# A change to a kernel

A Trainium2 kernel in Tile. Each change is traced through the code before it is run; then its result is given, and at the end why.

## The inputs

From the reference program:

~~~python
D_MODEL = 1024
BATCH = 1
SEQ = 256
DEPTH = 2
D_MIX = D_MODEL
HEAD_DIM = 64
DIFF_HEADS = D_MIX // 256
DIFF_QK_DIM = HEAD_DIM
DIFF_V_DIM = 2 * HEAD_DIM
DSA_HEADS = D_MIX // 256
DSA_DIM = HEAD_DIM
IDX_HEADS = D_MIX // 128
IDX_DIM = HEAD_DIM
FOX_HEADS = D_MIX // 256
FOX_DIM = HEAD_DIM
DIFF_WIDTH = DIFF_HEADS * DIFF_V_DIM
DSA_WIDTH = DSA_HEADS * DSA_DIM
FOX_WIDTH = FOX_HEADS * FOX_DIM
DSA_TOPK_MAX = 256
Q_BLOCK = 128
ROPE_THETA = 10000.0
LN_EPS = 1e-5
SUBLN_EPS = 1e-5
NEG_INF = -1e30
DEEPNORM_ALPHA = (2 * DEPTH) ** 0.25
DEEPNORM_BETA = (8 * DEPTH) ** -0.25
IDX_WEIGHT_SCALE = (IDX_HEADS * IDX_DIM) ** -0.5
VALUE_COLS = ('diff_v', 'dsa_v', 'fox_v')
IN_WIDTH = sum(n for _, n in IN_SPLITS)
CTX_LEN = 256
GRID_W = 64
EPS = 1e-6
D_CONV = 512
CONV_WIDTH = 31
GLA_HEADS = 4
GLA_DK = 64
GLA_DV = 128
GLA_QK = GLA_HEADS * GLA_DK
GLA_V = GLA_HEADS * GLA_DV
GLA_RANK = 16
GLA_GATE_NORM = 16.0
GLA_CHUNK = 64
ATT_HEADS = 8
ATT_KV_HEADS = 2
ATT_HD = 64
def setup_inputs(seed=0):
    out = dict(first_inputs(seed))
    for name, value in second_inputs(seed + 1).items():
        if name != "x":
            out[name + "_2"] = value
    return out
def setup_inputs(seed=0):
    import zlib
    import numpy as np
    out = dict(_drawn_inputs(seed))
    spreads = {}
    factors = {'b_f': 64.0,
     'lam_q1': 4.398,
     'lam_k1': 4.757,
     'lam_q2': 5.287,
     'g_subln': 8.0,
     'norm_g_2': 8.0,
     'b_mod_2': 6.679,
     'b_in_2': 8.0,
     'conv_dw_b_2': 8.0,
     'conv_ln_g_2': 8.0,
     'conv_ln_b_2': 8.0,
     'gla_b_gate_2': 8.0,
     'gla_norm_g_2': 8.0,
     'q_norm_g_2': 8.0,
     'k_norm_g_2': 8.0}
    for name, (base, spread) in spreads.items():
        noise = np.random.default_rng([zlib.crc32(name.encode()), seed]).standard_normal(out[name].shape)
        drawn = base * np.exp(spread * noise) if base else spread * noise
        out[name] = jnp.asarray(drawn.astype(out[name].dtype))
    for name, factor in factors.items():
        out[name] = (out[name] * factor).astype(out[name].dtype)
    return out
~~~

## The kernel

This version passes the check below. Parts that the changes do not touch are left out, as marked.

~~~python
import math
from contextlib import ExitStack
import numpy as np
import concourse.bass as bass
import concourse.tile as tile
from concourse import mybir
from concourse._compat import with_exitstack
F32 = mybir.dt.float32
F32R = mybir.dt.float32r
BF = mybir.dt.bfloat16
I32 = mybir.dt.int32
AF = mybir.ActivationFunctionType
OP = mybir.AluOpType
AX = mybir.AxisListType
PSUM = bass.MemoryType.PSUM
D = 1024
S = 256
KB = 8
NEG = -1e30
LOW = -3e38
ALPHA = 4 ** 0.25
KN = (5, 3, 4, 5, 2, 12, 6, 5, 4)
LOOK = (4, 2)
STEPS = ('A B ix0 E ix1 C ff ds0 ds1 D lam df0 df1 F G fo0 fo1 H h0 h1 I i0 i1', 'A B m1 ix0 E m2 ix1 C m3 ff ds0 ds1 D m4 lam df0 df1 F G m5 fo0 fo1 H h0 h1 I i0 i1')
_A = 'dsa_q dsa_k idx_k dsa_v idx_w fox_f'.split()
SPL1 = dict(diff_q=(0, 512), diff_k=(512, 512), diff_v=(1024, 512), dsa_q=(1536, 256), dsa_k=(1792, 64),
            dsa_v=(1856, 64), idx_q=(1920, 512), idx_k=(2432, 64), idx_w=(2496, 8), fox_q=(2504, 256),
            fox_k=(2760, 256), fox_v=(3016, 256), fox_f=(3272, 4), gate=(3276, 1024))
def units1():
    c = lambda *ns: [SPL1[n] for n in ns]
    u = {}
    for key, cols in (('A', c(*_A)), ('B', c('idx_q')), ('C', c('diff_q')), ('D', c('diff_k')), ('E', c('diff_v')),
                      ('H', [(3276, 512)]), ('I', [(3788, 512)])):
        u[key] = [(f'{key}{j}', 2 * j, 2, cols) for j in range(4)]
    u['F'] = [(f'F{2 * i + m}', 0, 8, [(SPL1[n][0] + 128 * m, 128)])
              for i, n in enumerate(('fox_q', 'fox_k')) for m in range(2)]
    u['G'] = [(f'G{j}', 4 * j, 4, c('fox_v')) for j in range(2)]
    return [e for st in STEPS[0].split() if st in u for e in u[st]]
def units1o():
    return [(f'O{c}{j}', 2 * j, 2, [(512 * c, 512)]) for c in range(2) for j in range(4)]
def ncols(cols):
    return sum(n for _, n in cols)
def pack(w, units):
    parts = []
    for _, k0, kk, cols in units:
        blk = w.reshape(-1, 128, w.shape[1])[k0:k0 + kk]
        blk = np.concatenate([blk[:, :, a:a + n] for a, n in cols], axis=2)
        parts.append(np.ascontiguousarray(blk.transpose(1, 0, 2)).reshape(-1))
    return np.concatenate(parts)
def unit_table(prefix, units, base):
    t = []
    for key, _, kk, cols in units:
# ... lines 53 to 56 left out
def bc(ap, shape):
    return ap.to_broadcast(shape)
class Ctx:
    pass
class WStream:
    def __init__(self, g, table, ahead_dma, ahead_split, f32):
        self.g, self.table = g, table
        self.idx = {t[0]: i for i, t in enumerate(table)}
# ... lines 65 to 69 left out
    def _dma(self):
# ... lines 71 to 74 left out
        t = g.sp.tile([128, kk * n], F32, name=f'wr_{key}', tag='wraw', bufs=g.RAW)
# ... lines 76 to 79 left out
    def _split(self):
# ... lines 81 to 85 left out
        wh = g.sp.tile([128, kk * n], F32R, name=f'wh_{key}', tag='wh', bufs=g.WB)
        wl = g.sp.tile([128, kk * n], F32R, name=f'wl_{key}', tag='wl', bufs=g.WB)
        g.nc.scalar.copy(wh, r)
# ... lines 89 to 117 left out
    for _ in range(3):
# ... lines 119 to 125 left out
def split_out(g, hi, lo, src, scale=1.0, scalar_ap=None):
    nc = g.nc
    sc = scalar_ap if scalar_ap is not None else scale
    nc.scalar.activation(hi, src, AF.Copy if scalar_ap is None else AF.Identity, scale=sc)
    return nc.vector.scalar_tensor_tensor(lo, src, sc, hi.bitcast(F32), op0=OP.mult, op1=OP.subtract)
def softmax_rows(g, ps, nh, K, scale, name):
    nc = g.nc
    mx = g.sp.tile([128, nh], F32, name=name + 'mx', tag='mx', bufs=6)
    nc.vector.tensor_reduce(mx, ps, axis=AX.X, op=OP.max)
    nb = g.sp.tile([128, nh], F32, name=name + 'nb', tag='nb', bufs=6)
    nc.vector.tensor_scalar(nb, mx, -scale, None, op0=OP.mult)
    return nb
def block1(g, l, xTh, xTl, xtok, W, last, extra=lambda c: None, pre_out=lambda: None, hold=None, each=lambda tb: None):
    nc, sp, pp = g.nc, g.sp, g.pp
    li = 0.8 - 0.6 * math.exp(-0.3 * l)
    P = lambda n: g.par(f'{n}{l}')
    idf, idb, msk = g.idf, g.idb, g.causal
    tbs = [slice(0, 128), slice(128, 256)]
    def gemm(key, n, post, nch=4, seq=False, fill=None):
        ps = [pp.tile([128, 512], F32, name=f'g{l}{key}{tb}', tag='gm', bufs=g.GM) for tb in range(2)]
        def part(tb, js):
            for j in js:
                wh, wl = W.get(f'{l}{key}{j}')
                nk = wh.shape[1]
# ... lines 150 to 156 left out
        for tb in range(2):
# ... lines 158 to 170 left out
        ps = pp.tile([128, 4, 128], F32, name=name + 'tp', tag='at', bufs=g.AT)
# ... lines 172 to 196 left out
        pt = pp.tile([128, 4, 128], F32, name=f'at{l}{tb}', tag='at', bufs=g.AT)
# ... lines 198 to 206 left out
    def idx_scores(tb):
        K = 128 * (tb + 1)
# ... lines 209 to 212 left out
        for hs in [range(p + o, p + o + 2 * hpb, 2) for o in range(0, 8, 2 * hpb) for p in range(2)]:
            ps = pp.tile([128, hpb, K], F32, name=f'is{l}{tb}{hs[0]}', tag='at', bufs=g.AT)
# ... lines 215 to 243 left out
    def attend(tb, nh, score, v_of, width, name, out):
        K = 128 * (tb + 1)
        nk = tb + 1
        sums = sp.tile([128, nh], F32, name=name + 'su', tag='su', bufs=4)
        po = pp.tile([128, nh, width], F32, name=name + 'po', tag='at', bufs=g.AT)
        for hs in (range(0, nh, 2), range(1, nh, 2)):
            n, h0 = len(hs), hs[0]
            ps = pp.tile([128, n, K], F32, name=f'{name}s{h0}', tag='at', bufs=g.AT)
            for j, h in enumerate(hs):
                score(ps[:, j, :], h, K)
            nb = softmax_rows(g, ps, n, K, 0.125, f'{name}{h0}')
            e = g.te([128, n, K], f'{name}e{h0}')
            for j, h in enumerate(hs):
                nc.scalar.activation(e[:, j, :], ps[:, j, :], AF.Exp, bias=nb[:, j:j + 1], scale=0.125,
                                     accum_out=sums[:, h:h + 1])
            pT = pp.tile([128, n, nk, 128], F32, name=f'{name}t{h0}', tag='at', bufs=g.AT)
# ... lines 260 to 262 left out
            eT = g.te([128, n, nk, 128], f'{name}T{h0}')
# ... lines 264 to 269 left out
        nc.tensor.matmul(ps, idb, msk, start=False, stop=True)
    def dsa(tb, sel):
# ... lines 272 to 275 left out
        def out(po, sums):
            rc = sp.tile([128, 4], F32, name=f'drc{l}{tb}', tag='rc', bufs=4)
# ... lines 278 to 286 left out
    def scalars():
# ... lines 288 to 293 left out
        le = sp.tile([128, 2], F32, name=f'le{l}', tag='le', bufs=1)
# ... lines 295 to 301 left out
    def diff(tb, nlam):
        K, nk = 128 * (tb + 1), tb + 1
        po = pp.tile([128, 4, 128], F32, name=f'dfo{l}{tb}', tag='at', bufs=g.AT)
        sums = sp.tile([128, 4, 2], F32, name=f'dfs{l}{tb}', tag='dfs', bufs=2)
        rcs = sp.tile([128, 4, 2], F32, name=f'dfr{l}{tb}', tag='dfr', bufs=2)
        hpg = 512 // K
        for h0 in range(0, 4, hpg):
            es, nbs = [], []
            for m in range(2):
                r = slice(64 * m, 64 * m + 64)
                ps = pp.tile([128, hpg, K], F32, name=f'df{l}{tb}{h0}{m}', tag='at', bufs=g.AT)
# ... lines 313 to 317 left out
                nb = softmax_rows(g, ps, hpg, K, 0.125, f'df{l}{tb}{h0}{m}')
                e = g.te([128, hpg, K], f'dfe{l}{tb}{h0}{m}')
                for j in range(hpg):
                    nc.scalar.activation(e[:, j, :], ps[:, j, :], AF.Exp, bias=nb[:, j:j + 1], scale=0.125,
                                         accum_out=sums[:, h0 + j, m:m + 1])
# ... lines 323 to 325 left out
            pT = pp.tile([128, hpg, nk, 128], F32, name=f'dft{l}{tb}{h0}', tag='at', bufs=g.AT)
# ... lines 327 to 333 left out
            eT = g.te([128, hpg, nk, 128], f'dfT{l}{tb}{h0}')
# ... lines 335 to 369 left out
        ps = pp.tile([4, 256], F32, name=f'fc{l}', tag='at', bufs=g.AT)
# ... lines 371 to 374 left out
    def fox(tb):
# ... lines 376 to 381 left out
        def out(po, sums):
            rc = sp.tile([128, 4], F32, name=f'frc{l}{tb}', tag='rc', bufs=4)
# ... lines 384 to 394 left out
            ps = pp.tile([128, 512], F32, name=f'gF{l}{i}', tag='gm', bufs=g.GM)
# ... lines 396 to 400 left out
        nc.scalar.activation(tg, ps, AF.Tanh, scale=0.5)
# ... lines 402 to 405 left out
        pt = pp.tile([128, 4, 128], F32, name=f'mt{l}{c}{tb}', tag='at', bufs=g.AT)
# ... lines 407 to 433 left out
    for st in STEPS[l].split():
# ... lines 435 to 452 left out
    def norm(tb):
        y = mixed[:, tb, :]
        nm = sp.tile([128, 1], F32, name=f'nm{l}{tb}', tag='nm', bufs=2)
# ... lines 456 to 458 left out
        nc.scalar.activation(sq, y, AF.Square, bias=nm, accum_out=ss)
        r = rsqrt(g, ss, 1, 1.0 / 1024, 1e-5, f'ln{l}{tb}')
        for c in range(2):
            cs = slice(512 * c, 512 * c + 512)
            nc.vector.tensor_scalar(y[:, cs], y[:, cs], nm, r, op0=OP.add, op1=OP.mult)
            pt = pp.tile([128, 4, 128], F32, name=f'yt{l}{tb}{c}', tag='at', bufs=g.AT)
# ... lines 465 to 467 left out
            if last:
                for i in range(4):
                    k = 4 * c + i
                    nc.scalar.activation(nxT[:, k, tbs[tb]], pt[:, i, :], AF.Identity, scale=lg[:, k:k + 1],
                                         bias=lb[:, k:k + 1])
# ... lines 473 to 489 left out
    def out_add(ps, c, tb):
        cs = slice(512 * c, 512 * c + 512)
        nc.vector.scalar_tensor_tensor(mixed[:, tb, cs], xtok[:, tb, cs], ALPHA, ps, op0=OP.mult, op1=OP.add,
                                       accum_out=s2[tb][:, c:c + 1])
    pss = [pp.tile([128, 512], F32, name=f'go{l}{tb}0', tag='gm', bufs=g.GM) for tb in range(2)]
    for j in range(4):
        for tb in range(2):
            out_mm(pss[tb], 0, [j], tb)
    for tb in range(2):
        out_add(pss[tb], 0, tb)
    for tb in range(2):
        ps = pp.tile([128, 512], F32, name=f'go{l}{tb}1', tag='gm', bufs=g.GM)
# ... lines 502 to 504 left out
    for tb in range(2):
# ... lines 506 to 521 left out
def units_in2():
# ... lines 523 to 528 left out
    akv = [O2['ak'], (O2['lf'][0], 32), O2['av']]
# ... lines 530 to 551 left out
TAPS = (3, 5)
TAPG = 5
def mod_unit(g, l, W, c, whole=False):
    nc, sp, pp = g.nc, g.sp, g.pp
    n = 2 if whole else 4
    ps = pp.tile([n, 512], F32, name=f'mod{l}{c}', tag='gm', bufs=g.GM)
# ... lines 558 to 571 left out
    pt = pp.tile([128, 4, 2], F32, name=f'modt{l}{c}', tag='at', bufs=g.AT)
    for i in range(4):
        nc.tensor.matmul(pt[:, i, :], r[:, 128 * i:128 * i + 128], g.idf[0:2, 0:2] if whole else g.sel4, start=True, stop=True)
    nc.vector.tensor_add(g.mod[l][:, 4 * c:4 * c + 4, :], pt,
                         g.bmod[l][:, 4 * c:4 * c + 4, None].to_broadcast([128, 4, 2]))
    if c in (2, 3):
        k = slice(4 * (c - 2), 4 * (c - 2) + 4)
        nc.vector.scalar_tensor_tensor(g.modA[l][:, k], g.mod[l][:, 4 * c:4 * c + 4, :], 1.0,
                                       g.ng[l][:, k, None].to_broadcast([128, 4, 2]), op0=OP.add, op1=OP.mult)
def norm_prep(g, l, seqs, hT, a, n):
    nc, sp, pp = g.nc, g.sp, g.pp
    nm = f'np{l}{seqs[0][1]}{a}'
    nb, ns = n // 128, len(seqs)
    ss = pp.tile([128, ns * nb], F32, name=nm + 'ss', tag='at', bufs=g.AT)
    nk = 512 // n
    for j, (sT, w) in enumerate(seqs):
        pr = g.t2([128, 2, 256], f'{nm}pr{j}')
        for i in range(8 // nk):
            q = g.t2([128, nk, n], f'{nm}q{j}{i}')
            nc.scalar.activation(q, sT[:, nk * i:nk * i + nk, a:a + n], AF.Square)
# ... lines 592 to 597 left out
            if nk == 4:
                nc.vector.tensor_add(q[:, 2], q[:, 2], q[:, 3])
                nc.vector.tensor_add(p, p, q[:, 2])
        for b in range(nb):
            c = nb * j + b
            for i in range(2):
                nc.tensor.matmul(ss[:, c:c + 1], pr[:, i, 128 * b:128 * b + 128], g.ones[:, 0:1], start=i == 0, stop=i == 1)
    y = rsqrt(g, ss, ns * nb, 1.0 / 1024, 1e-6, nm)
    rb = pp.tile([128, ns * n], F32, name=nm + 'rb', tag='at', bufs=g.AT)
    for c in range(ns * nb):
        nc.tensor.matmul(rb[:, 128 * c:128 * c + 128], y[:, c:c + 1].to_broadcast([128, 128]), g.idf, start=True, stop=True)
    for j, (sT, w) in enumerate(seqs):
        ts = slice(256 * w + a, 256 * w + a + n)
        for k in range(0, 8, nk):
            x = g.t2([128, nk, n], f'{nm}x{j}{k}')
            for i in range(nk):
                sh = g.mod[l][:, k + i, w:w + 1]
                hh, hl = (t[(k + i) // 4][:, (k + i) % 4, ts] for t in hT)
                nc.vector.scalar_tensor_tensor(x[:, i], sT[:, k + i, a:a + n], g.modA[l][:, k + i, w:w + 1],
                                               rb[:, n * j:n * j + n], op0=OP.mult, op1=OP.mult)
                nc.scalar.activation(hh, x[:, i], AF.Identity, bias=sh)
                nc.vector.scalar_tensor_tensor(hl, x[:, i], sh, hh.bitcast(F32), op0=OP.add, op1=OP.subtract)
def new_hT(g, l):
    return [[g.k8([128, 4, 512], f'hT{s}{i}_{l}', F32R) for i in range(2)] for s in 'hl']
def block2(g, l, hT, res_of, W, out=None, fill=lambda i: None):
    nc, sp, pp = g.nc, g.sp, g.pp
    full = l == 0
    T0, NT = (0, 512) if full else (256, 256)
    TB = range(4) if full else range(2, 4)
    tks = slice(T0, 512)
    idf = g.idf
    b_all, hb = g.bin[l], g.hbin[l]
    blk = lambda n, i: slice(BLK[n] + i, BLK[n] + i + 1)
    t2 = lambda nm, w=512, dt=F32: g.t2([128, w], f'{nm}_{l}', dt)
    k8 = lambda nm, sh, dt=F32: g.k8(sh, f'{nm}_{l}', dt)
    tgt = lambda nm: sp.tile([128, NT], F32, name=f'{nm}_{l}', tag='tg', bufs=4)
    hTh, hTl = hT
    def fm(key, ts=tks):
        wh, wl = W.get(f'{l}{key}')
        n = ts.stop - ts.start
        ps = pp.tile([128, 512], F32, name=f'f{l}{key}', tag='gm', bufs=g.GM)
        for k in range(8):
            mm3(nc, ps[:, :n], wh[:, k], wl[:, k], hTh[k // 4][:, k % 4, ts], hTl[k // 4][:, k % 4, ts], k == 0, k == 7)
        return ps[:, :n]
    def tm(key, nch, tbs, n, post, seq=False):
        ps = {tb: pp.tile([128, 512], F32, name=f't{l}{key}{tb}', tag='gm', bufs=g.GM) for tb in tbs}
        def part(tb, js):
            c = slice(128 * tb, 128 * tb + 128)
            for j in js:
                wh, wl = W.get(f'{l}{key}{j}')
                for kk in range(wh.shape[1]):
# ... lines 649 to 651 left out
        h = 0 if seq else nch // 2
        for j in range(h):
            for tb in tbs:
                part(tb, [j])
        for tb in tbs:
            part(tb, range(h, nch))
            post(ps[tb][:, :n], tb)
    def row(nm, n, parts=128):
        t = sp.tile([parts, n], F32, name=f'{nm}_{l}', tag='row', bufs=g.ROW)
# ... lines 661 to 672 stand in the diff
        nc.scalar.activation(sq, src, AF.Square)
        nc.vector.tensor_reduce(ss, sq.rearrange("p (h d) -> p h d", d=64), axis=AX.X, op=OP.add)
    def rope2(x, nh, tb, which, nm):
        cos, sin = g.rope2[l][:, which, 0, tb], g.rope2[l][:, which, 1, tb]
        t = t2(nm + 'rt', 64 * nh)
        v5 = lambda a: a.rearrange("p (h a f d) -> p h a f d", a=2, f=2, d=16)
        s4 = sin.rearrange("p (a f d) -> p a f d", a=2, f=2)
        for f in range(2):
            nc.vector.tensor_mul(v5(t)[:, :, :, f, :], v5(x)[:, :, :, 1 - f, :],
                                 s4[:, None, :, f, :].to_broadcast([128, nh, 2, 16]))
        x3 = x.rearrange("p (h d) -> p h d", d=64)
        nc.vector.tensor_mul(x3, x3, cos[:, None, :].to_broadcast([128, nh, 64]))
        nc.vector.tensor_add(x, x, t)
    def gain(x, nh, which):
        x3 = x.rearrange("p (h d) -> p h d", d=64)
        nc.vector.tensor_mul(x3, x3, g.qkg[l][:, which, None, :].to_broadcast([128, nh, 64]))
    kss = sp.tile([128, 8], F32, name=f'kss{l}', tag='kss', bufs=1)
    kbs = []
# ... lines 691 to 697 stand in the diff
        nc.scalar.copy(lrT[0:32, 128 * tb:128 * tb + 128], pt)
        qk_sq(kb, 2, kss[:, 2 * tb:2 * tb + 2], f'k{tb}')
        ksl = kss[:, 2 * tb:2 * tb + 2]
        ky = rsqrt(g, ksl, 2, 1.0 / 64, 1e-6, f'kn{l}{tb}')
        k3 = kb.rearrange("p (h d) -> p h d", d=64)
        nc.vector.tensor_mul(k3, k3, ky[:, :, None].to_broadcast([128, 2, 64]))
        if tb < 2:
            gain(kb, 2, 1)
        else:
            rope2(kb, 2, tb - 2, 1, f'k{tb}')
        kd = t2(f'kd{tb}', 256)
        nc.vector.tensor_copy(kd.rearrange("p (a b d) -> p a b d", a=2, b=2), k3[:, :, None, :].to_broadcast([128, 2, 2, 64]))
# ... lines 710 to 716 stand in the diff
        qsl = rs[:, tb, :]
        qk_sq(qb, 8, qsl, f'q{tb}')
        y = rsqrt(g, qsl, 8, 1.0 / 64, 1e-6, f'qn{l}{tb}')
        nc.vector.tensor_scalar(qsl, y, 0.125, None, op0=OP.mult)
        if tb < 2:
# ... lines 722 to 732 stand in the diff
    tm('AKV', 3, (2, 3), 288, post_k, seq=full)
    if full:
        tm('AQ', 4, (0, 1), 512, post_q)
    tm('AQ', 4, (2, 3), 512, post_q, seq=full)
    NS = NT // 256
    upad, ucv = [], []
    for i in range(4):
        pv = fm(f'Va{i}')
        pg = fm(f'Vb{i}')
        up = sp.tile([128, NS, 286], F32, name=f'up{l}{i}', tag='up', bufs=g.UP)
# ... lines 743 to 746 left out
        nc.scalar.activation(tg, pg, AF.Tanh, scale=0.5, bias=hb[:, blk('glu', i)])
# ... lines 748 to 752 left out
    def conv_taps():
        for i in range(4):
            ucv.append(sp.tile([128, NT], F32, name=f'ucv{l}{i}', tag='up', bufs=g.UP))
            o = ucv[i].rearrange("p (s t) -> p s t", t=256)
            for j in range(31):
                src = upad[i][:, :, j:j + 256]
                if j == 0:
                    yield nc.vector.tensor_scalar(o, src, dw[:, i, 0:1], g.dwb[l][:, i:i + 1], op0=OP.mult, op1=OP.add)
                else:
                    yield nc.vector.scalar_tensor_tensor(o, src, dw[:, i, j:j + 1], o, op0=OP.mult, op1=OP.add)
    taps = conv_taps()
    def some_taps(n, anchor):
        for _ in range(n):
# ... lines 766 to 814 stand in the diff
        nc.scalar.activation(qkT[:, 2 + mb, :], ps, AF.Identity, bias=b_all[:, blk('gk', mb)])
    for mb in range(2):
        ps = fm(f'GQ{mb}')
        nc.scalar.activation(qkT[:, mb, tks], ps, AF.Identity, scale=0.125, bias=g.bq8[l][:, mb:mb + 1])
    gv = k8('gv', [128, 4, 512])
    for t in ((0, 1), (2, 3)):
        tm('GV', 4, t, 512, lambda ps, tb: nc.vector.tensor_add(gv[:, tb, :], ps, gvb), seq=t[0] == 0)
    st2 = g.t2([128, 2, 2, 128], f'sts{l}')
    sts = [st2[:, d] for d in range(2)]
    def gla(part):
        need_o = full or part == 1
        tsl = slice(256 * part, 256 * part + 256)
        gw = k8(f'gw{part}', [128, 2048]) if part else gw0
        of = gw[:, 0:1024].rearrange("p (t h e) -> p t h e", t=2, h=4)
        la = [t2(f'la{part}{tb}') for tb in range(2)]
        me = [t2(f'me{part}{tb}') for tb in range(2)]
        for tb in range(2):
            z = pp.tile([128, 512], F32, name=f'z{l}{part}{tb}', tag='at', bufs=g.AT)
            c = 256 * part + 128 * tb
            nc.tensor.matmul(z, lrT[:, c:c + 128], wup, start=True, stop=True)
            nc.vector.tensor_scalar(la[tb], z, 0.0, None, op0=OP.min)
            nc.vector.scalar_tensor_tensor(me[tb], la[tb], 2.0, z, op0=OP.mult, op1=OP.subtract)
            ex = nc.scalar.activation(me[tb], me[tb], AF.Exp)
        for tb in range(2):
            ln = nc.scalar.activation(me[tb], me[tb], AF.Ln, bias=1.0)
            g.after(ln, ex)
            nc.vector.tensor_sub(la[tb], la[tb], me[tb])
        for d in range(2):
            nm = f'gl{l}{part}{d}'
            cum = pp.tile([128, 2, 256], F32, name=nm + 'cum', tag='at', bufs=g.AT)
            for pr in range(2):
                for tb in range(2):
                    c0 = 256 * d + 128 * pr
                    nc.tensor.matmul(cum[:, pr, 128 * tb:128 * tb + 128], la[tb][:, c0:c0 + 128], g.gmask[:, d, :],
# ... lines 849 to 853 left out
            nc.scalar.activation(dec, last, AF.Exp, scale=1.0 / 16)
            r3 = lambda t: t.rearrange("p (r t) -> p r t", r=2)
            ks = t2(nm + 'ks')
            nc.vector.tensor_sub(ks.rearrange("p (r c t) -> p r c t", r=2, c=4),
                                 last[:, :, :, None].to_broadcast([128, 2, 4, 64]), cum4)
            nc.scalar.activation(ks, ks, AF.Exp, scale=1.0 / 16)
            nc.vector.tensor_mul(r3(ks), r3(ks), qkT[:, 2:4, tsl])
            if need_o:
                qi, ki = r3(t2(nm + 'qi')), r3(t2(nm + 'ki'))
                nc.scalar.activation(qi, cum, AF.Exp, scale=1.0 / 16)
                nc.scalar.activation(ki, cum, AF.Exp, scale=-1.0 / 16)
                nc.vector.tensor_mul(qi, qi, qkT[:, 0:2, tsl])
                nc.vector.tensor_mul(ki, ki, qkT[:, 2:4, tsl])
            pt = pp.tile([128, 2, 2, 128], F32, name=nm + 'ktp', tag='at', bufs=g.AT)
            for tb in range(2):
                for pr in range(2):
                    nc.tensor.transpose(pt[:, tb, pr, :], r3(ks)[:, pr, 128 * tb:128 * tb + 128], idf)
            kt = t2(nm + 'kt').rearrange("p (a b c) -> p a b c", a=2, b=2)
            nc.scalar.copy(kt, pt)
            pc = [pp.tile([128, 2, 2, 128], F32, name=f'{nm}c{par}', tag='at', bufs=g.AT) for par in range(2)]
            for par in range(2):
                r = slice(64 * par, 64 * par + 64)
                for tb in range(2):
                    for h in range(4):
                        pr, hf = divmod(h, 2)
                        nc.tensor.matmul(pc[par][64 * hf:64 * hf + 64, tb, pr, :], kt[r, tb, pr, 64 * hf:64 * hf + 64],
                                         gv[r, 2 * part + tb, 128 * h:128 * h + 128], start=True, stop=True)
            order = [3, 2, 1, 0] if d else [0, 1, 2, 3]
            S = gw[:, 1024:1792].rearrange("p (i r e) -> p i r e", i=3, r=2)
            before = [sts[d] if part else None] + [S[:, i] for i in range(3)]
            for i, c in enumerate(order):
                if part and i == 3:
# ... lines 886 to 897 left out
            for hf in range(2):
                pa = pp.tile([128, 4, 128], F32, name=f'{nm}a{hf}', tag='at', bufs=g.AT)
                r = slice(64 * hf, 64 * hf + 64)
                for tb in range(2):
                    c = slice(128 * tb, 128 * tb + 128)
# ... lines 903 to 907 left out
            for hf in range(2):
                po = pp.tile([128, 2, 2, 128], F32, name=f'{nm}o{hf}', tag='at', bufs=g.AT)
# ... lines 910 to 928 left out
        nm = f'gn{l}{part}'
# ... lines 930 to 934 left out
        for tb in range(2):
            nc.vector.tensor_mul(of[:, tb], of[:, tb], y[:, 4 * tb:4 * tb + 4, None].to_broadcast([128, 4, 128]))
            pt = pp.tile([128, 4, 128], F32, name=f'{nm}t{tb}', tag='at', bufs=g.AT)
# ... lines 938 to 958 left out
    def branch(bi, n, o, yh, yl, ntaps):
        for i in range(4):
            for mb in range(2):
                f = 2 * i + mb
                pm = fm(f'{n}_{f}')
# ... lines 964 to 970 left out
            for mb in range(2):
                f = 2 * i + mb
                a = acc[f // 4][:, f % 4, :]
                py = pp.tile([128, 512], F32, name=f'y{o}{l}{f}', tag='gm', bufs=g.GM)
                for k in range(4):
                    c = slice(128 * mb, 128 * mb + 128)
                    mm3(nc, py[:, :NT], wh[:, k, c], wl[:, k, c], yh[:, k, :], yl[:, k, :], k == 0, k == 3)
                if bi == 0:
                    last = nc.vector.scalar_tensor_tensor(a, sg[mb], 1.0, py[:, :NT], op0=OP.add, op1=OP.mult)
                else:
                    nc.vector.scalar_tensor_tensor(sg[mb], sg[mb], 1.0, py[:, :NT], op0=OP.add, op1=OP.mult)
                    last = nc.vector.tensor_add(a, a, sg[mb])
                some_taps(ntaps, last)
    def conv_finish():
        for _ in taps:
            pass
        ns = []
        for tb in range(NT // 128):
            pt = pp.tile([128, 4, 128], F32, name=f'cvt{l}{tb}', tag='at', bufs=g.AT)
            for f in range(4):
                nc.tensor.transpose(pt[:, f, :], ucv[f][:, 128 * tb:128 * tb + 128], idf)
            st = sp.tile([128, 6], F32, name=f'cvs{l}{tb}', tag='cvs', bufs=4)
            nc.vector.bn_stats(st, pt.rearrange("p f t -> p (f t)"))
            mv = sp.tile([128, 2], F32, name=f'cvm{l}{tb}', tag='cvm', bufs=4)
            nc.vector.bn_aggr(mv, st)
            y = rsqrt(g, mv[:, 1:2], 1, 1.0, 1e-6, f'cv{l}{tb}')
            n = t2(f'cvn{tb}')
            nc.vector.tensor_scalar(n, pt.rearrange("p f t -> p (f t)"), mv[:, 0:1], y, op0=OP.subtract, op1=OP.mult)
            ns.append(n)
        for f in range(4):
            pt = pp.tile([128, NT], F32, name=f'cvb{l}{f}', tag='at', bufs=g.AT)
            for tb in range(NT // 128):
                nc.tensor.transpose(pt[:, 128 * tb:128 * tb + 128], ns[tb][:, 128 * f:128 * f + 128], idf)
            tz = t2(f'cvz{f}', NT)
            nc.scalar.activation(tz, pt, AF.Tanh, scale=g.hclg[l][:, f:f + 1], bias=g.hclb[l][:, f:f + 1])
# ... lines 1006 to 1008 left out
    q = k8('qag', [128, 4, NT])
    gw0 = k8('gw0', [128, 2048])
    yh, yl = yk8('ag')
    acc = [k8(f'acc{i}', [128, 4, NT]) for i in range(2)]
    gate_split('ag', lambda f: aoT[:, f, :], 1.0, q, yh, yl)
    branch(0, 'm3', 'oa', yh, yl, TAPG)
    with g.tc.high_priority(g.tc.cur_priority - p0):
        goT = k8('goT', [128, 4, NT])
        gla(0)
        gla(1)
    q = k8('qgg', [128, 4, NT])
# ... lines 1020 to 1026 left out
    mh = [k8(f'mgh{i}', [128, 4, NT], F32R) for i in range(2)]
    ml = [k8(f'mgl{i}', [128, 4, NT], F32R) for i in range(2)]
# ... lines 1029 to 1032 left out
    for f in range(8):
        wh, wl = W.get(f'{l}o{f}')
        ps = pp.tile([128, 512], F32, name=f'po{l}{f}', tag='gm', bufs=g.GM)
        for k in range(8):
            mm3(nc, ps[:, :NT], wh[:, k], wl[:, k], mh[k // 4][:, k % 4, :], ml[k // 4][:, k % 4, :], k == 0, k == 7)
        nc.vector.scalar_tensor_tensor(xT[:, f, :], ps[:, NT - 256:NT], g.mod[l][:, 16 + f, 1:2], xT[:, f, :],
# ... lines 1039 to 1045 left out
def rope_tab1():
    inv = np.float32(10000.0) ** (-np.arange(0, 64, 2, dtype=np.float32) / np.float32(64))
    ang = np.arange(256, dtype=np.float32)[:, None] * inv[None, :].astype(np.float32)
    c, s = np.cos(ang).astype(np.float32), np.sin(ang).astype(np.float32)
    t = np.stack([np.concatenate([c, c], 1), np.concatenate([-s, s], 1)], axis=1)
    return t.reshape(2, 128, 2, 64).transpose(1, 0, 2, 3).reshape(128, 256)
def rope_tab2():
    t = np.arange(256)
    fr = np.float32(10000.0) ** (-np.arange(16, dtype=np.float32) / np.float32(16))
    ar = (t // 64).astype(np.float32)[:, None] * fr
    ac = (t % 64).astype(np.float32)[:, None] * fr
    c = np.concatenate([np.cos(ar), np.cos(ar), np.cos(ac), np.cos(ac)], 1)
# ... lines 1058 to 1064 stand in the diff
    hs = np.zeros((128, 4, 128), np.float32)
    for h in range(4):
# ... lines 1067 to 1073 stand in the diff
def fm(v):
    return v.reshape(-1, 128).T
def rows(v):
    return np.broadcast_to(v.reshape(1, -1), (128, v.size))
PAR1 = [(f'{n}{l}', w) for l in range(2) for n, w in (('bf', 4), ('gs', 1), ('lng', 8), ('lnb', 8), ('lam', 256))]
PAR2 = [(f'{n}{l}', w) for l in range(2) for n, w in
        (('ng', 8), ('bmod', 24), ('bin', NBLK), ('dw', 124), ('dwb', 4), ('clg', 4), ('clb', 4), ('ggn', 1),
         ('qkg', 128))] + [('cc', 16)]
def par1(inp):
    out = []
    for l in range(2):
        out += [rows(inp['b_f'][l]), fm(inp['g_subln'][l]), fm(inp['ln_g'][l]), fm(inp['ln_b'][l]),
                rows(np.concatenate([inp[n][l] for n in ('lam_q1', 'lam_k1', 'lam_q2', 'lam_k2')]))]
    return np.ascontiguousarray(np.concatenate(out, axis=1))
def par2(inp):
    out = []
    for l in range(2):
        b = inp['b_in_2'][l]
        bb = np.concatenate([b[O2[n][0]:O2[n][0] + O2[n][1]] for n in BLK])
        dw = inp['conv_dw_w_2'][l].T.reshape(4, 128, 31).transpose(1, 0, 2).reshape(128, 124)
        out += [fm(inp['norm_g_2'][l]), fm(inp['b_mod_2'][l]), fm(bb), dw, fm(inp['conv_dw_b_2'][l]),
                fm(inp['conv_ln_g_2'][l]), fm(inp['conv_ln_b_2'][l]), fm(inp['gla_norm_g_2'][l]),
                rows(np.concatenate([inp['q_norm_g_2'][l], inp['k_norm_g_2'][l]]))]
    out.append(np.stack([fm(inp['c_ctx_2']), fm(inp['c_2'][0])], axis=2).reshape(128, 16))
    return np.ascontiguousarray(np.concatenate(out, axis=1))
def rowpar(inp):
# ... lines 1100 to 1104 left out
    return np.ascontiguousarray(np.concatenate(out))
def wup(inp):
    w = np.zeros((2, 33, 512), np.float32)
# ... lines 1108 to 1111 left out
def xT_layout(x):
    return np.ascontiguousarray(x.T.reshape(8, 128, 256).transpose(1, 0, 2)).reshape(128, 2048)
def host_arrays(inp):
    h = dict(xt=xT_layout(inp['x'][0]), xtok=inp['x'][0], ctxt=xT_layout(inp['ctx_2'][0]), cst=consts(CST),
             par1=par1(inp), par2=par2(inp), rowp=rowpar(inp), wup=wup(inp))
    for i, lst in enumerate(CST1):
# ... lines 1118 to 1130 left out
    for nm, w in lst:
        v[nm] = tile_[:, o:o + w]
        o += w
    return v
def width(lst):
    return sum(w for _, w in lst)
def setup(ctx, tc, ins):
    g = type('G', (), {})()
    nc = g.nc = tc.nc
    g.tc = tc
    cp = g.cp = ctx.enter_context(tc.tile_pool(name="cst", bufs=1))
    g.pp = ctx.enter_context(tc.tile_pool(name="psum", bufs=4, space=PSUM))
    sp = g.sp = ctx.enter_context(tc.tile_pool(name="act", bufs=1))
    g.GM, g.AT, g.RAW, g.WB, g.ROW, g.K8, g.T2, g.UP, g.TE = KN
    g.k8 = lambda shape, name, dt=F32: sp.tile(shape, dt, name=name, tag='k8', bufs=g.K8)
    g.te = lambda shape, name, dt=F32: sp.tile(shape, dt, name=name, tag='te', bufs=g.TE)
    g.t2 = lambda shape, name, dt=F32: sp.tile(shape, dt, name=name, tag='t2', bufs=g.T2)
    g.dram = ctx.enter_context(tc.tile_pool(name="dram", bufs=1, space=bass.MemoryType.DRAM))
    nosync = mybir.DependencyInfo(mybir.DependencyClass.NoSync, mybir.DependencyReason.DATA)
    g.after = lambda a, b: tc.add_manual_dep(a.ins, b.ins.name, nosync, reason="one engine, this order")
# ... lines 1151 to 1157 stand in the diff
    return g
def setup1(g, ins, W):
    nc = g.nc
    v = {}
    def load(nm, lst, more=0):
        c = g.sp.tile([128, width(lst) + more], F32, name=nm, tag='up', bufs=g.UP)
        nc.sync.dma_start(c[:, 0:width(lst)], ins[nm])
        v.update(views(c, lst))
        return c
# ... lines 1167 to 1169 left out
    nc.vector.tensor_copy(g.idb, g.idf)
    g.causal = c[:, width(CST1[0]):].bitcast(BF)
    def more():
        load('cst11', CST1[1])
        g.tri, g.cmul, g.clow = v['tri'], v['cmul'], v['clow']
# ... lines 1175 to 1182 left out
    g.lnrow = ins['rowp'][0:2048][None, :].to_broadcast([128, 2048])
def setup_mod(g, ins, W):
    nc, cp = g.nc, g.cp
    pt = cp.tile([128, width(PAR2)], F32, name="par2")
# ... lines 1187 to 1197 left out
    nc.scalar.activation(t, v['cc'], AF.Tanh, scale=0.5)
# ... lines 1199 to 1204 left out
def setup2(g, ins):
# ... lines 1206 to 1211 left out
    g.hbin, g.bq8, g.hclg, g.hclb, g.ggn, g.rope2 = [], [], [], [], [], []
    for l in L:
        def scaled(src, s, nm):
            t = cp.tile([128, src.shape[1]], F32, name=f'{nm}{l}')
# ... lines 1216 to 1222 left out
        g.rope2.append(None)
    g.rowsrc = {}
    rp = ins['rowp']
    for i, (n, o, w) in enumerate((('gvb', 0, 512), ('aqb', 512, 512), ('akvb', 1024, 288))):
        g.rowsrc[n] = lambda l, o=o, w=w: rp[2048 + 1312 * l + o:2048 + 1312 * l + o + w][None, :].to_broadcast([128, w])
    g.rowsrc['wup'] = lambda l: ins['wup'][l]
def rope2_tables(g, l):
    nc = g.nc
    r = g.t2([128, 2, 2, 2, 64], f'rope2_{l}')
    g.rope2[l] = r
# ... lines 1233 to 1235 left out
        for tb in range(2):
# ... lines 1237 to 1239 left out
def load_x(g, ins, W):
    nc = g.nc
    x32 = g.k8([128, 8, 256], 'x0T')
    xTh = g.k8([128, 8, 256], 'xTh0', F32R)
    xTl = g.k8([128, 8, 256], 'xTl0', F32R)
# ... lines 1245 to 1256 left out
def table(src, prefix, units):
    t, _ = unit_table(prefix, units, 0)
# ... lines 1259 to 1261 left out
    for w, nm, kk in (('wc', 'oc', 4), ('wg', 'og', 4), ('wa', 'oa', 4), ('wo', 'o', 8)):
# ... lines 1263 to 1268 left out
def program(ctx, tc, ins, out, parts=(1, 2)):
# ... lines 1270 to 1288 left out
    for l in range(2):
        t2 = tables2(ins, l)
        o = [t2[f'{l}{k}'] for k in ORDER2]
        tab += o[:3] + m1[0] + o[3:-8] + m1[1] + o[-8:] + m1[2] if l == 0 else o
    W = WStream(g, tab, LOOK[0], LOOK[1], f32)
# ... lines 1294 to 1299 left out
    def loaded(src, nm, key=None):
# ... lines 1301 to 1317 left out
    if 1 in parts:
        xTh, xTl = load_x(g, ins, W)
        setup1(g, ins, W)
        st = block1(g, 0, xTh, xTl, lambda: load_xtok(g, ins, W), W, False)
# ... lines 1322 to 1344 left out
def kernel(**inputs):
# ... lines 1346 to 1350 left out
    ins = {k[3:-5]: nc.dram_tensor(k, a.shape, mybir.dt.from_np(a.dtype), kind="ExternalInput").ap()
# ... lines 1352 to 1358 left out
~~~

## The check

Each version is built for the chip and then run in the instruction-level simulator with its race detector on. The run must end, and the outputs must be finite and agree with the reference within bounds. A version can fail by a data race, a semaphore race, a deadlock, NaN or inf, wrong values, a read of memory that it has not written, or a refusal by the build. The simulator fills memory that was never written with NaN and refuses most reads of bytes that still belong to an earlier tile. Tile gives a tile its slot at its first write; tiles of one tag take their slots in the order in which the code first writes them, while other ready work may be reordered; a deadlock over slots is found when the kernel is built.

## Change 1, to the kernel above

~~~diff
--- before.py
+++ after.py
@@ -661,12 +661,13 @@
         g.after(nc.sync.dma_start(t, g.rowsrc[nm](l)), W.last)
         return t
     akvb, aqb, wup, gvb = row('akvb', 288), row('aqb', 512), row('wup', 512, 33), row('gvb', 512)
-    akv = k8('akv', [128, 2048])
-    avt = akv[:, 0:512].rearrange("p (t d) -> p t d", t=4)
-    akT = akv[:, 512:1536].rearrange("p (a t) -> p a t", a=2)
+    av2 = k8('av2', [128, 4, 2, 128])
+    nc.gpsimd.memset(av2[:, :, :, 64:128], 2.0)
+    k12 = k8('k12', [128, 2, 2, 512], F32R)
+    nc.vector.tensor_copy(k12[64:72, 1], g.ones[64:72, 0:1, None].to_broadcast([8, 2, 512]))
     lrT = sp.tile([33, 512], F32, name=f'lrT{l}', tag='lrT', bufs=1)
     nc.gpsimd.memset(lrT[32:33, :], 1.0)
-    aqT = k8('aqT', [128, 4, NT])
+    qtok = k8('qtok', [128, NT // 128, 512])
     rs = sp.tile([128, 4, 8], F32, name=f'rs{l}', tag='rs', bufs=1)
     def qk_sq(src, nh, ss, nm):
         sq = t2(nm + 'sq', 64 * nh)
@@ -691,7 +692,8 @@
     def post_k(ps, tb):
         kl = t2(f'kb{tb}', 160)
         nc.vector.tensor_add(kl, ps[:, 0:160], akvb[:, 0:160])
-        nc.vector.tensor_add(avt[:, tb, :], ps[:, 160:288], akvb[:, 160:288])
+        nc.vector.tensor_add(av2[:, tb, :, 0:64], ps[:, 160:288].rearrange("p (a d) -> p a d", a=2),
+                             akvb[:, 160:288].rearrange("p (a d) -> p a d", a=2))
         kb = kl[:, 0:128]
         pt = pp.tile([32, 128], F32, name=f'lrt{l}{tb}', tag='at', bufs=g.AT)
         nc.tensor.transpose(pt, kl[:, 128:160], idf)
@@ -710,7 +712,10 @@
         pt = pp.tile([128, 2, 128], F32, name=f'akt{l}{tb}', tag='at', bufs=g.AT)
         for i in range(2):
             nc.tensor.transpose(pt[:, i, :], kd[:, 128 * i:128 * i + 128], idf)
-        nc.scalar.copy(akT[:, :, 128 * tb:128 * tb + 128], pt)
+        ts = slice(128 * tb, 128 * tb + 128)
+        nc.scalar.copy(k12[:, 0, :, ts], pt)
+        nc.scalar.copy(k12[0:64, 1, :, ts], pt[0:64])
+        nc.vector.tensor_sub(k12[64:128, 0, :, ts], pt[64:128], k12[64:128, 0, :, ts].bitcast(F32))
     def post_q(ps, tb):
         qb = t2(f'qb{tb}')
         nc.vector.tensor_add(qb, ps, aqb)
@@ -722,11 +727,8 @@
             gain(qb, 8, 0)
         else:
             rope2(qb, 8, tb - 2, 0, f'q{tb}')
-        pt = pp.tile([128, 4, 128], F32, name=f'aqt{l}{tb}', tag='at', bufs=g.AT)
-        for i in range(4):
-            nc.tensor.transpose(pt[:, i, :], qb[:, 128 * i:128 * i + 128], idf)
-        c = 128 * tb - T0
-        nc.scalar.copy(aqT[:, :, c:c + 128], pt)
+        nc.vector.tensor_mul(qtok[:, tb - TB[0]].rearrange("p (h d) -> p h d", d=64), qb.rearrange("p (h d) -> p h d", d=64),
+                             qsl[:, :, None].to_broadcast([128, 8, 64]))
     aoT = k8('aoT', [128, 4, NT])
     tm('AKV', 3, (0, 1), 288, post_k)
     fill(0)
@@ -766,49 +768,67 @@
             t = next(taps, None)
             if t is not None:
                 g.after(t, anchor)
-    def attend2(tb):
-        part = tb // 2
-        K = 256 if part == 0 else 512
-        nk = K // 128
-        groups = [(0, 2), (1, 3), (4, 6), (5, 7)] if part == 0 else [(h,) for h in range(8)]
-        nm = f'at{l}{tb}'
+    def scores(tb, kv):
+        nm = f'at{l}{tb}{kv}'
+        K = 256 if tb < 2 else 512
+        q = qtok[:, tb - TB[0]].rearrange("p (h d) -> p h d", d=64)
+        pq = pp.tile([128, 4, 128], F32, name=nm + 'q', tag='at', bufs=g.AT)
+        for h in range(4):
+            nc.tensor.matmul(pq[:, h, :], q[:, 4 * kv + h, None, :].to_broadcast([128, 2, 64]), idf, start=True, stop=True)
+        q1 = g.te([128, 4, 128], nm + 'q1', F32R)
+        q2 = g.te([128, 4, 128], nm + 'q2', F32R)
+        nc.scalar.copy(q1, pq)
+        nc.vector.tensor_sub(q2[0:64], pq[0:64], q1[0:64].bitcast(F32))
+        mx = sp.tile([128, 4], F32, name=nm + 'mx', tag='mx', bufs=6)
+        yield q1, q2
+        n = 512 // K
+        for h in range(0, 4, n):
+            ps = pp.tile([128, n, K], F32, name=f'{nm}s{h}', tag='at', bufs=g.AT)
+            for j in range(n):
+                nc.tensor.matmul(ps[:, j, :], q1[:, h + j, :], k12[:, 0, kv, 0:K], start=True, stop=False)
+                nc.tensor.matmul(ps[:, j, :], q2[0:64, h + j, :], k12[0:64, 1, kv, 0:K], start=False, stop=True)
+            some_taps(TAPS[l], nc.vector.tensor_reduce(mx[:, h:h + n], ps, axis=AX.X, op=OP.max))
+            if h + n < 4:
+                yield
+        ms = sp.tile([128, 2, 4], F32R, name=nm + 'ms', tag='nb', bufs=6)
+        nc.vector.tensor_scalar(ms[:, 0], mx, -1.0, None, op0=OP.mult)
+        nc.vector.scalar_tensor_tensor(ms[:, 1], mx, -1.0, ms[:, 0].bitcast(F32), op0=OP.mult, op1=OP.subtract)
+        pm = pp.tile([72, 128], F32, name=nm + 'mt', tag='at', bufs=g.AT)
+        nc.tensor.matmul(pm, ms.bitcast(F32).rearrange("p a h -> p (a h)")[:, None, :].to_broadcast([128, 9, 8]), idf,
+                         start=True, stop=True)
+        nc.vector.tensor_mul(q2[64:72], pm[64:72, None, :].to_broadcast([8, 4, 128]),
+                             g.hm[64:72, :, None].to_broadcast([8, 4, 128]))
+        yield
+    def weigh(tb, kv, q1, q2):
+        nm = f'at{l}{tb}{kv}'
+        nk = 2 if tb < 2 else 4
+        po = pp.tile([128, 4, 128], F32, name=nm + 'po', tag='gm', bufs=g.GM)
+        for b in range(nk):
+            bs = slice(128 * b, 128 * b + 128)
+            pe = pp.tile([128, 4, 128], F32, name=f'{nm}e{b}', tag='at', bufs=g.AT)
+            nc.tensor.matmul(pe, k12[:, 0, kv, bs], q1, start=True, stop=False)
+            nc.tensor.matmul(pe, k12[0:72, 1, kv, bs], q2[0:72], start=False, stop=True)
+            e = g.te([128, 4, 128], f'{nm}x{b}')
+            nc.scalar.activation(e, pe, AF.Exp)
+            nc.tensor.matmul(po, av2[:, b, kv, :], e, start=b == 0, stop=b == nk - 1)
+            if b < nk - 1:
+                yield
+        rc = t2(nm + 'rc').rearrange("p (h t) -> p h t", t=128)
+        nc.vector.reciprocal(rc[0:64], po[64:128])
         c = 128 * tb - T0
-        sums = sp.tile([128, 8], F32, name=nm + 'su', tag='asu', bufs=2)
-        po = pp.tile([128, 8, 64], F32, name=nm + 'po', tag='at', bufs=g.AT)
-        for hs in groups:
-            n, h0 = len(hs), hs[0]
-            ps = pp.tile([128, n, K], F32, name=f'{nm}s{h0}', tag='at', bufs=g.AT)
-            for j, h in enumerate(hs):
-                r = slice(64 * (h % 2), 64 * (h % 2) + 64)
-                nc.tensor.matmul(ps[:, j, :], aqT[r, h // 2, c:c + 128], akT[r, h // 4, 0:K], start=True, stop=True)
-            mx = sp.tile([128, n], F32, name=f'{nm}mx{h0}', tag='mx', bufs=6)
-            some_taps(TAPS[l], nc.vector.tensor_reduce(mx, ps, axis=AX.X, op=OP.max))
-            nb = sp.tile([128, n], F32, name=f'{nm}nb{h0}', tag='nb', bufs=6)
-            rsl = rs[:, tb, h0:h0 + 2 * n - 1:2]
-            nc.vector.scalar_tensor_tensor(nb, mx, -1.0, rsl, op0=OP.mult, op1=OP.mult)
-            e = g.te([128, n, K], f'{nm}e{h0}')
-            for j, h in enumerate(hs):
-                nc.scalar.activation(e[:, j, :], ps[:, j, :], AF.Exp, bias=nb[:, j:j + 1], scale=rs[:, tb, h:h + 1],
-                                     accum_out=sums[:, h:h + 1])
-            pT = pp.tile([128, n, nk, 128], F32, name=f'{nm}t{h0}', tag='at', bufs=g.AT)
-            for j in range(n):
-                for b in range(nk):
-                    nc.tensor.transpose(pT[:, j, b, :], e[:, j, 128 * b:128 * b + 128], idf)
-            eT = g.te([128, n, nk, 128], f'{nm}T{h0}')
-            nc.scalar.copy(eT, pT)
-            for j, h in enumerate(hs):
-                for b in range(nk):
-                    nc.tensor.matmul(po[:, h, :], eT[:, j, b, :], avt[:, b, 64 * (h // 4):64 * (h // 4) + 64], start=b == 0,
-                                     stop=b == nk - 1)
-        nc.vector.reciprocal(sums, sums)
-        o = t2(nm + 'o')
-        nc.vector.tensor_mul(o.rearrange("p (h d) -> p h d", d=64), po, sums[:, :, None].to_broadcast([128, 8, 64]))
-        pt = pp.tile([128, 4, 128], F32, name=nm + 'ot', tag='at', bufs=g.AT)
-        for i in range(4):
-            nc.tensor.transpose(pt[:, i, :], o[:, 128 * i:128 * i + 128], idf)
-        nc.scalar.activation(aoT[:, :, c:c + 128], pt, AF.Copy, scale=0.5)
-    for tb in TB:
-        attend2(tb)
+        for f in range(2):
+            nc.vector.tensor_mul(aoT[64 * f:64 * f + 64, 2 * kv:2 * kv + 2, c:c + 128], po[0:64, f::2, :], rc[0:64, f::2, :])
+        yield
+    prev = iter(())
+    for tb, kv in [(tb, kv) for tb in TB for kv in range(2)]:
+        nxt = scores(tb, kv)
+        qs = next(nxt)
+        for st in range(4):
+            next(prev, None)
+            next(nxt, None)
+        prev = weigh(tb, kv, *qs)
+    for _ in prev:
+        pass
     qkT = k8('qkT', [128, 4, 512])
     for mb in range(2):
         ps = fm(f'GK{mb}', ts=slice(0, 512))
@@ -1058,7 +1078,7 @@
     s = np.concatenate([-np.sin(ar), np.sin(ar), -np.sin(ac), np.sin(ac)], 1)
     return np.stack([c, s]).reshape(2, 2, 128, 64).transpose(2, 0, 1, 3).reshape(128, 256)
 CST1 = [[('rope1', 256)], [('tri', 128), ('cmul', 128), ('clow', 128), ('causal', 128)], [('hsel', 512)]]
-CST = [('ident', 128), ('ones', 128), ('rope2', 256), ('gmask', 256), ('sel4', 2)]
+CST = [('ident', 128), ('ones', 128), ('rope2', 256), ('gmask', 256), ('sel4', 2), ('hm', 4)]
 def consts(lst):
     i = np.arange(128)
     le = (i[:, None] <= i[None, :])
@@ -1067,7 +1087,8 @@
         hs[h, h] = 1
     same = (i[:, None] // 64) == (i[None, :] // 64)
     gm = np.concatenate([le & same, le.T & same], axis=1)
-    d = dict(ident=np.eye(128), tri=le, ones=np.ones((128, 128)), cmul=le.T, clow=np.where(le.T, 0, LOW),
+    hm = np.stack([i % 4 == h for h in range(4)], 1)
+    d = dict(hm=hm, ident=np.eye(128), tri=le, ones=np.ones((128, 128)), cmul=le.T, clow=np.where(le.T, 0, LOW),
              causal=np.where(le.T, 0, NEG), rope1=rope_tab1(), hsel=hs.reshape(128, 512), rope2=rope_tab2(),
              gmask=gm, sel4=np.stack([i % 2 == 0, i % 2 == 1], 1))
     return np.concatenate([d[n].astype(np.float32) for n, _ in lst], axis=1)
@@ -1151,7 +1172,7 @@
     c = cp.tile([128, width(CST)], F32, name="cst")
     g.load_cst = lambda: nc.sync.dma_start(c, ins['cst'])
     v = views(c, CST)
-    g.idf, g.ones, g.sel4 = v['ident'], v['ones'], v['sel4'][0:4]
+    g.idf, g.ones, g.sel4, g.hm = v['ident'], v['ones'], v['sel4'][0:4], v['hm']
     g.gmask = v['gmask'].rearrange("p (a t) -> p a t", a=2)
     g.rope2c = v['rope2'].rearrange("p (a t d) -> p a t d", a=2, t=2)
     g.idb = cp.tile([128, 128], BF, name="idb")
~~~

### Trace

1. The hunks in order.
 - Rows: `akv` gives way to `av2` [128,4,2,128] and `k12` [128,2,2,512] F32R, and `aqT` gives way to `qtok`. All carry tag k8. A memset of 2.0 and a copy of ones into `k12[64:72, 1]` are added.
 - `post_k`: v goes to `av2[..., 0:64]`, and k goes to `k12` as a rounded part and a remainder.
 - `post_q`: the transpose is gone, and `qtok` receives q times `qsl`.
 - `attend2` is replaced by the generators `scores` and `weigh`. They use tags `at` (pq, ps, pm, pe), `gm` (po), `te` (q1, q2, e), `mx`, `nb` and `t2`, and a driver loop interleaves them.
 - Constants: `hm`, 4 columns, is added to CST, its dict and `g.hm`. `KN` is untouched.

2. Key layout. `kd` repeats each kv head twice, so `pt[:, a, :]` holds k in rows 0..63 and again in rows 64..127. `k12[:, 0]` first takes the rounded value in all rows. The subtraction then turns rows 64..127 into the remainder, reading its own bytes element for element. `k12[0:64, 1]` is the rounded value and `k12[64:72, 1]` is 1. Rows 72..127 of plane 1 are never written. Are they read? The matmuls take `k12[0:64, 1]` and `k12[0:72, 1]`, so they are not.

3. Query layout. The stationary operand `q[:, 4 * kv + h, None, :]` broadcast to [128,2,64] has 128 columns, so `pq[:, h, :]` is q transposed, twice. q1 is the rounded value in both halves and q2[0:64] is the remainder. The sum is qhi·khi + qhi·klo + qlo·khi, the usual three products. The scale 0.125 and the norm are already in `qtok` through `qsl`, whose value `y*0.125` is written before. The token index `tb - TB[0]` is 0..3 when full and 0..1 otherwise, and `NT // 128` matches.

4. Maximum rows. `ms` flattened has column r = 4a+h. Nine repeats give 72 output rows, and row 64+r holds column r. The mask `hm[64+r, h']` is (64+r)%4 == h', which is r%4 == h'. Each head therefore picks its high and low parts of -max, and the ones rows of `k12` add them. q2[64:72] is written before `weigh` reads it, because the driver advances `nxt` four times. For K=512, n=1: the trips run h=0, 1, 2, and the fourth does h=3 and then the max rows. For K=256 two trips are enough. This closes correctly.

5. Output. With `av2` columns 64..127 equal to 2, po rows 64..127 hold twice the sum, and the reciprocal gives 0.5/sum, which replaces the old scale 0.5. `f::2` takes heads f and f+2 into chunks 2kv and 2kv+1 at rows 64f. This matches the old order of heads. The multiply has one PSUM input (po) and one SBUF input (rc), which the Trainium skill's PSUM page permits.

6. PSUM size. Each of pq, ps, pe and po has at most 512 fp32 columns, which is one bank. `GM`=5 and `AT`=3 fill the 8 banks. The 4 pq groups of a bank open and close one after another, and each ps slice closes before the next opens. No partial sum is lost to a cleared bit.

7. Slots of tag `te`: KN = (5, 3, 4, 5, 2, 12, 6, 5, 4), so `g.TE` is 4 and `g.AT` is 3. How many te tiles are alive at once? The driver runs `qs = next(nxt)` first, which writes q1 and q2 of the new pair. It then calls `next(prev)`, which writes e of the old pair. The old q1 and q2 are still needed by every later pe. The old pair holds 2, the new pair holds 2, and e would be a fifth tile in 4 slots.

8. Does that block for nk=2? Take full layer 0, pair (0,1), with prev = weigh(0,0). The at tiles in code order after pq are pe0, ps0, pe1. pe0 waits for its exp, which waits for an e slot. ps0 needs only q1, q2 and `k12` and is freed by `tensor_reduce`. pe1 takes a third slot. Its matmuls do not depend on e0, so they may be scheduled ahead. After pe1 the old q1 and q2 have no reader left, two te slots come free, and e0 and e1 proceed. Here the shortage resolves itself.

9. The same for nk=4: pair (2,1), prev = weigh(2,0). te holds q1, q2 of (2,0) and q1, q2 of (2,1), so it is full. In at order: pe0, ps(h=0), pe1, ps(h=1), pe2, ps(h=2), pe3, ps(h=3), pm. The exp of pe0 needs e0, which needs a te slot.
 - The old q1 and q2 are released only after pe3, by the two matmuls into `pe` at b=3.
 - The new q1 and q2 are released only after their own weigh, which is traced later. Its e tiles also come after e0 in tag order.
 - pe0, pe1 and pe2 each hold an at bank until its exp is done. ps tiles can be freed, but pe0 keeps slot 1, pe1 slot 2 and pe2 slot 3.
 - Even before pe3, the next in tag order is ps(h=2), which finds no bank.

10. Can reordering break the cycle? e0 could have a slot if it were first written before the new q1 and q2, but one tag is written in code order and `next(nxt)` comes first. pe3 would need a fourth at bank, and AT is 3. po lives in `gm` and frees nothing for at. The cycle is: e0 waits for the release of q1(2,0), that waits for pe3, pe3 waits for a bank held by pe0..pe2, and those wait for e0, e1 and e2. No order of ready work avoids it.

11. Remaining places. Layer 1 has TB = 2, 3 only, so every `weigh` has nk=4 and pair (2,1) hits the same cycle. Tag k8 gains one tile while 12 slots stand. `av2`, `k12` and `qtok` have no reader printed after attention, so later k8 tiles can follow. `mx` and `nb` have 6 slots each for one live tile per pair. CST grows by 16 bytes per partition. The lines that might alter `TE` elsewhere are left out, and the only printed assignment gives 4.

12. Weighing. The arithmetic, the masks, the head order and the written ranges agree with the old code. The one fault is certain on every schedule: five te tiles are needed in four slots, and three at banks cannot carry four pe tiles past the shortage. The slot allocation finds it when the kernel is built, before any value is computed. The forecast is a deadlock.

Verdict before the run: it deadlocks (chance of passing: 6 in 100).

### Result

The version was refused by the build.

~~~text
AssertionError: matmul: the stationary operand (lhsT) lowers to [[2048, 128], [0, 2], [1, 64]], which must be a [K, M] pattern with exactly one free dimension (got 3 dims including the partition dim); slice or rearrange lhsT so its free dims merge (the compiler back end: "RHS AP can only have one free dimension")
  line 1365, in kernel_body: program(ctx, tc, ins, out.rearrange("p (k t) -> p k t", k=8))
  line 1357, in program: xT, cT = block2(g, 0, hT0, load_res, W, fill=fill)
  line 825, in block2: qs = next(nxt)
  line 777, in scores: nc.tensor.matmul(pq[:, h, :], q[:, 4 * kv + h, None, :].to_broadcast([128, 2, 64]), idf, start=True, stop=True)
~~~

## Trying a fix

The message refuses a stationary operand with two free dims: [0, 2] is the repeat and [1, 64] the head's columns, while 2048 is the partition step of `qtok`, 4 * 512. Step 3 accepted this 128-column broadcast; the added `pq` matmul set it off. `ms` broadcast to [128, 9, 8] has the same slip. The repair here supplies both halves of `pq` and rows 64..71 of `pm` from plain two-dim operands. Addressing the output rows does so without another copy. Steps 7 to 10 also hold: with nk=4, `e` lacks a `te` slot until `pe3`, for which three `at` banks are too few. Placing `e` in the equally wide `t2` tag leaves four `te` slots for two q1, q2 pairs and keeps the interleaving.

~~~diff
--- before.py
+++ after.py
@@ -775,5 +775,6 @@
         pq = pp.tile([128, 4, 128], F32, name=nm + 'q', tag='at', bufs=g.AT)
         for h in range(4):
-            nc.tensor.matmul(pq[:, h, :], q[:, 4 * kv + h, None, :].to_broadcast([128, 2, 64]), idf, start=True, stop=True)
+            for f in range(2):
+                nc.tensor.matmul(pq[64 * f:64 * f + 64, h, :], q[:, 4 * kv + h, :], idf, start=True, stop=True)
         q1 = g.te([128, 4, 128], nm + 'q1', F32R)
         q2 = g.te([128, 4, 128], nm + 'q2', F32R)
@@ -795,6 +796,5 @@
         nc.vector.scalar_tensor_tensor(ms[:, 1], mx, -1.0, ms[:, 0].bitcast(F32), op0=OP.mult, op1=OP.subtract)
         pm = pp.tile([72, 128], F32, name=nm + 'mt', tag='at', bufs=g.AT)
-        nc.tensor.matmul(pm, ms.bitcast(F32).rearrange("p a h -> p (a h)")[:, None, :].to_broadcast([128, 9, 8]), idf,
-                         start=True, stop=True)
+        nc.tensor.matmul(pm[64:72], ms.bitcast(F32).rearrange("p a h -> p (a h)"), idf, start=True, stop=True)
         nc.vector.tensor_mul(q2[64:72], pm[64:72, None, :].to_broadcast([8, 4, 128]),
                              g.hm[64:72, :, None].to_broadcast([8, 4, 128]))
@@ -809,5 +809,5 @@
             nc.tensor.matmul(pe, k12[:, 0, kv, bs], q1, start=True, stop=False)
             nc.tensor.matmul(pe, k12[0:72, 1, kv, bs], q2[0:72], start=False, stop=True)
-            e = g.te([128, 4, 128], f'{nm}x{b}')
+            e = g.t2([128, 4, 128], f'{nm}x{b}')
             nc.scalar.activation(e, pe, AF.Exp)
             nc.tensor.matmul(po, av2[:, b, kv, :], e, start=b == 0, stop=b == nk - 1)
~~~

Both stationary operands now have one free dim, and every row that is read is still written: `pq` by two 64-row outputs, `pm` at 64..71. Two pairs of q1 and q2 fill the four `te` slots, while each `e` returns its `t2` slot after one `po` matmul, so the bank cycle opens. SBUF does not grow by this patch. Risks are the 8-row output at partition 64, the 72-row F32R matmul and unseen holders of `t2` or `k8`; a pass is likelier than not. Chance of passing: 77 in 100.

The patched version passed the check.

The run confirms that all the patched operands are accepted and the outputs agree with the reference; the patched version was not run on a chip. The patch cures the refusal and keeps the change's interleaving. It gives up some room in `t2`, whose 6 slots now also serve `e`. No run tested the hunks apart, so neither the slot deadlock nor the need to move `e` is proven.

## Why change 1 failed

The rule comes from the message: a stationary operand is a [K, M] pattern whose free dims merge into one. A step of 0 cannot merge with the run of 64 that it repeats.

Before the change the rule held at these lines. `aqT[r, h // 2, c:c + 128]` was the stationary operand, one dense run. Elsewhere, `y[:, c:c + 1].to_broadcast([128, 128])` repeats a single column, which is also one free dim.

On a chip. The build refuses this version, so no program exists and nothing reaches a chip.

The trace in hindsight. Step 3 went wrong. It wrote that the operand "has 128 columns" and passed it, counting elements where the number of free dims decides. Step 4 did the same with "Nine repeats give 72 output rows". No step asked whether either stationary operand is legal.

Steps 7 to 10 counted five live `te` tiles in 4 slots and banks held by `pe0` to `pe2`. The counts agree with the printed loops, but the deadlock was never run. The patched version mends the operands and moves `e` to `t2` together, so its pass does not show whether the old slots would have deadlocked.

Step 12 called the slot shortage "The one fault" and forecast a deadlock, but the build reported a different fault first. The operand was refused at the matmul call itself, the first time that the body of `scores` ran.

To carry over. When a change feeds a matmul's stationary operand from a broadcast or sliced view, write out its step and count pairs and check that the free dims merge into one; the column total does not show it.
